# A change to a kernel

A Trainium2 kernel in raw Bass. Each change is traced through the code before it is run; then its result is given, and at the end why.

## The inputs

From the reference program:

~~~python
D_MODEL = 1024
BATCH = 1
SEQ = 256
DEPTH = 2
N_EVEN = (DEPTH + 1) // 2
N_ODD = DEPTH // 2
EPS = 1e-6
ROPE_THETA = 10000.0
D_FF = -(-(8 * D_MODEL) // (3 * 256)) * 256
CONV_WIDTH = D_MODEL // 2
POOL_WIDTH = D_MODEL - CONV_WIDTH
POOL_WINDOWS = (2, 4, 8, 16)
POOL_GROUP = POOL_WIDTH // len(POOL_WINDOWS)
SHORT_CONV_K = 3
EVEN_IN = 3 * CONV_WIDTH + POOL_WIDTH
HEAD_DIM = 64
NSA_WIDTH = D_MODEL // 2
NSA_HEADS = NSA_WIDTH // HEAD_DIM
NSA_KV_GROUPS = 2
GROUP_SIZE = NSA_HEADS // NSA_KV_GROUPS
KV_WIDTH = NSA_KV_GROUPS * HEAD_DIM
CMP_BLOCK = 32
CMP_STRIDE = 16
CMP_HIDDEN = 4 * HEAD_DIM
SEL_BLOCK = 64
N_SELECT = 8
WINDOW = 512
Q_BLOCK = 128
FORCE_SCORE = 1e4
NEG = -1e30
TINY = 1e-30
CONF_WIDTH = D_MODEL - NSA_WIDTH
CONF_K = 31
ODD_PARTS = (NSA_WIDTH, KV_WIDTH, KV_WIDTH, KV_WIDTH, KV_WIDTH, KV_WIDTH, KV_WIDTH,
             3 * NSA_HEADS, 2 * CONF_WIDTH)
ODD_IN = sum(ODD_PARTS)
DEPTH_2 = 1
W_BR = D_MODEL // 2
N_BRANCH = 3
MOBA_BLOCK = 256
def setup_inputs(seed=0):
    out = dict(first_inputs(seed))
    for name, value in second_inputs(seed + 1).items():
        if name != "x":
            out[name + "_2"] = value
    return out
def setup_inputs(seed=0):
    import zlib
    import numpy as np
    out = dict(_drawn_inputs(seed))
    spreads = {}
    factors = {'q_norm': 8.0,
     'k_norm': 8.0,
     'cmp_pos': 5.177,
     'conf_dw_b': 6.494,
     'conf_ln_g': 5.13,
     'conf_ln_b': 8.0,
     'ln_g_2': 8.0,
     'qk_g_2': 8.0,
     'sinks_2': 59.579,
     'rel_bias_2': 3.526}
    for name, (base, spread) in spreads.items():
        noise = np.random.default_rng([zlib.crc32(name.encode()), seed]).standard_normal(out[name].shape)
        drawn = base * np.exp(spread * noise) if base else spread * noise
        out[name] = jnp.asarray(drawn.astype(out[name].dtype))
    for name, factor in factors.items():
        out[name] = (out[name] * factor).astype(out[name].dtype)
    return out
~~~

## The kernel

This version passes the check below. Parts that the changes do not touch are left out, as marked.

~~~python
from contextlib import ExitStack
import numpy as np
import concourse.bass as bass
from concourse import mybir
F32 = mybir.dt.float32
F32R = mybir.dt.float32r
ALU = mybir.AluOpType
ACT = mybir.ActivationFunctionType
AX = mybir.AxisListType
P = 128
T = 256
NT = T // P
D = 1024
KC = D // P
FF = 2816
HD = 64
EPS = 1e-6
NEG = -1e30
TINY = 1e-30
CW = 512
CC = CW // P
WINDOWS = (2, 4, 8, 16)
CONF_K = 31
N_CMP = (T - 32) // 16 + 1
N_BUCKETS = 32
H_TOT = 40
DREL = T + P
# ... lines 28 to 32 left out
V_NORM_MIX, V_NORM_FFN, V_LN2, V_CONV_A, V_POOL_S, V_DWB, V_LNG, V_LNB, V_QK, V_POS = (
    0, 16, 32, 40, 52, 56, 60, 64, 68, 74)
V_ROWS = 106
def constants():
    t = np.arange(T)
    inv = (1.0 / (np.float32(10000.0) ** (np.arange(0, HD, 2, dtype=np.float32) / np.float32(HD)))).astype(np.float32)
# ... lines 39 to 80 left out
    for kv in range(2):
# ... lines 82 to 86 left out
def build(nc, a, out):
    ctx = ExitStack()
    with ctx:
        def sb(name, shape, dt=F32):
            return ctx.enter_context(nc.sbuf_tensor(name + "_sb", shape, dt))
        def sem(name):
            return ctx.enter_context(nc.semaphore(name))
# ... lines 94 to 99 left out
        yhi = sb("yhi", [P, KC, T], F32R)
        ylo = sb("ylo", [P, KC, T], F32R)
        gwhi = sb("gwhi", [P, KC, 24], F32R)
        gwlo = sb("gwlo", [P, KC, 24], F32R)
        ident = sb("ident", [P, P])
        vec = sb("vec", [P, V_ROWS])
        dwv = sb("dwv", [P, CONF_K, CC])
        qk8 = sb("qk8", [P, 6])
        eps = sb("eps", [P, 1])
        nhalf = sb("nhalf", [P, 24])
# ... lines 110 to 120 left out
        ps = ctx.enter_context(nc.psum_tensor("ps", [P, 8, 512], F32))
        scratch = sb("scratch", [P, SCRATCH])
        def carver(start=0):
            at = [start]
            def carve(*shape):
                n = int(np.prod(shape))
                part = scratch[:, at[0]:at[0] + n]
                at[0] += n
                assert at[0] <= SCRATCH, at[0]
                if len(shape) > 1:
                    names = "abcd"[:len(shape)]
                    part = part.rearrange(f"p ({' '.join(names)}) -> p {' '.join(names)}",
                                          **{c: m for c, m in zip(names, shape)})
                return part
# ... lines 135 to 138 left out
        carve = carver()
# ... lines 140 to 144 left out
        carve = carver(NT * D)
# ... lines 146 to 160 left out
        carve = carver(NT * D)
        th = carve(2, 2, T)
        dsq = th.rearrange("p a b t -> p (a b) t")
        zp = carve(CC, T + CONF_K - 1)
        zc = carve(CC, T)
        rstd = carve(T)
        uk = carve(NT, 6, 2, HD)
        cosn = carve(NT, HD // 2)
        sinn = carve(NT, HD // 2)
        causal = carve(T)
        qT = carve(CC, T)
# ... lines 172 to 177 stand in the diff
        kcn = carve(4, 2, 2, HD)[0:N_CMP]
        vcs = carve(2, HD)[0:N_CMP]
        g2 = carve(HD)[0:N_CMP]
        kcT = carve(2, 16)
        seen = carve(NT, N_CMP)
        unseen = carve(NT, N_CMP)
        gwr = carve(KC, 24)
# ... lines 185 to 188 left out
        u_ss = carve(2, NT, 12)
        u_inv = carve(NT, 12)
        kc_ss = carve(3, 2)[0:N_CMP]
        early = carver(scratch_at(carve))
        uq = early(NT, 8, HD)
        usq = early(12, HD)
        rt = early(4, 20, HD // 2)
        gains = early(16, HD)
        hb = early(NT, 24, HD)
# ... lines 198 to 202 left out
        carve = carver()
# ... lines 204 to 218 left out
        carve = carver(SCRATCH - 8 * T)
# ... lines 220 to 222 left out
        bias_dram = nc.dram_tensor("bias_rows_dram", (H_TOT, P, DREL), F32, kind="Internal").ap()
        JOB_START, JOB_TAIL = (3, 1, 1, 1, 0), (1, 1, 1, 10, 1)
        tile_landed = [sem(f"tile_landed{r}") for r in range(RAW)]
        hi_ready, lo_ready, tile_used = sem("hi_ready"), sem("lo_ready"), sem("tile_used")
# ... lines 227 to 248 left out
        silu_ready, gu_ready, gu_hi, gu_lo = sem("silu_ready"), sem("gu_ready"), sem("gu_hi"), sem("gu_lo")
        stored = sem("stored")
        s_ready, s_shifted, p_ready, pT_ready, pT_copied, pv_done, o_copied = (
            sem("s_ready"), sem("s_shifted"), sem("p_ready"), sem("pT_ready"), sem("pT_copied"),
            sem("pv_done"), sem("o_copied"))
        m1_consts, zpad_set, g_hi, g_lo, gates_done, gate_tanh, gate_ready = (
            sem("m1_consts"), sem("zpad_set"), sem("g_hi"), sem("g_lo"), sem("gates_done"), sem("gate_tanh"),
            sem("gate_ready"))
        th_ready, z_ready, conf_step, u_copied, u_squared, u_summed, u_mean, u_root = (
            sem("th_ready"), sem("z_ready"), sem("conf_step"), sem("u_copied"), sem("u_squared"),
            sem("u_summed"), sem("u_mean"), sem("u_root"))
# ... lines 260 to 265 stand in the diff
        kc_copied, kc_step, kc_summed, kc_T, kcT_ready = (
            sem("kc_copied"), sem("kc_step"), sem("kc_summed"), sem("kc_T"), sem("kcT_ready"))
        cs_ready, cs_step, cs_exp, pc_T, pcT_ready, oc_done = (
            sem("cs_ready"), sem("cs_step"), sem("cs_exp"), sem("pc_T"), sem("pcT_ready"), sem("oc_done"))
        fin_w, fin_v, fin_p, oacc_ready, oT_done, oT_hi, oT_lo = (
            sem("fin_w"), sem("fin_v"), sem("fin_p"), sem("oacc_ready"), sem("oT_done"), sem("oT_hi"),
            sem("oT_lo"))
        ln_mm, ln_dev, ln_sq, ln_root, ln_inv, ln_norm, z_silu, z_hi, z_lo = (
            sem("ln_mm"), sem("ln_dev"), sem("ln_sq"), sem("ln_root"), sem("ln_inv"), sem("ln_norm"),
            sem("z_silu"), sem("z_hi"), sem("z_lo"))
# ... lines 276 to 295 left out
        def load_tile(sp, n0, src, i=0):
# ... lines 297 to 300 left out
        def product(dst, l_hi, l_lo, r_hi, r_lo, first, last):
            nc.tensor.matmul(dst, l_hi, r_hi, start=first, stop=False)
            nc.tensor.matmul(dst, l_hi, r_lo, start=False, stop=False)
            return nc.tensor.matmul(dst, l_lo, r_hi, start=False, stop=last)
# ... lines 305 to 307 left out
        def mm_feature(n, bank):
            nc.tensor.wait_ge(lo_ready, n + 1)
            hi, lo = w_parts(n, KC)
# ... lines 311 to 316 left out
        def mm_rows(n, lhs_hi, lhs_lo, k0, first, last, bank=0):
            hi, lo = w_parts(n, 2)
# ... lines 319 to 385 left out
        def ffn_sp(sp, l, n):
            def step(c, i):
# ... lines 388 to 405 left out
        def ffn_dve(dve, l, n):
            def step(c, i):
# ... lines 408 to 423 left out
        def ffn_pe(pe, l, n):
# ... lines 425 to 430 left out
            def step(c, i):
# ... lines 432 to 434 left out
                for t, bank in ((g, b), (g + 1, b + 1)):
                    pe.wait_ge(lo_ready, i * 6 + (t + 1))
                    hi, lo = w_parts(t, KC)
# ... lines 438 to 495 left out
        def group_out(act, g, dst, src=lambda bank: bank):
# ... lines 497 to 514 left out
        for i in range(NT):
            for br in range(2):
                for h in range(8):
                    half = slice((h % 2) * HD, (h % 2) * HD + HD)
                    jobs1.append((qT[half, h // 2, i * P:(i + 1) * P], kT[half, br, h // 4, 0:(i + 1) * P],
                                  causal[:, (1 - i) * P:T], [uk[:, j, 3 + 2 * br, h // 4, :] for j in range(i + 1)],
# ... lines 521 to 528 stand in the diff
            mm_feature(CONF[0][1], 1)
            for t in range(2):
                for half in range(2):
                    n = TOK + 2 * t + half
                    pe.wait_ge(lo_ready, n + 1)
                    hi, lo = w_parts(n, 4)
                    for i in range(NT):
                        tok = slice(i * P, (i + 1) * P)
# ... lines 537 to 544 left out
            hi, lo = w_parts(n, KC)
            for i in range(NT):
                tok = slice(i * P, (i + 1) * P)
                for k in range(KC):
                    mm = product(ps[:, 2 + i, 256:280], hhi[:, k, tok], hlo[:, k, tok], gwhi[:, k, :],
                                 gwlo[:, k, :], k == 0, k == KC - 1)
                for k in range(KC):
                    mm = product(ps[:, 2 + i, 0:256], hhi[:, k, tok], hlo[:, k, tok], hi[:, k, :],
                                 lo[:, k, :], k == 0, k == KC - 1)
            mm.then_inc(tile_used, 1)
            pe.wait_ge(th_ready, 1)
            mm_feature(CONF[1][0], 0)
# ... lines 557 to 572 stand in the diff
                if m in CMP_STEP:
                    r = CMP_STEP.index(m)
                    kv, half = r // 2, r % 2
# ... lines 576 to 600 stand in the diff
                if m == KCT_STEP:
                    pe.wait_ge(kc_step, 5)
                    pe.wait_ge(kc_copied, 2)
                    for g in range(2):
                        mm = nc.tensor.transpose(ps[:, 7, g * 16:g * 16 + N_CMP],
                                                 kcn[:, 3, g, :, :].rearrange("p c d -> p (c d)"),
                                                 ident[0:N_CMP, 0:N_CMP])
                    mm.then_inc(kc_T, 1)
                if m in SC_STEP:
# ... lines 610 to 613 left out
                    for h in range(8):
                        half = slice((h % 2) * HD, (h % 2) * HD + HD)
# ... lines 616 to 632 left out
                if m in OT_STEP:
                    i = OT_STEP.index(m)
                    pe.wait_ge(oacc_ready, i + 1)
                    for c in range(4):
                        mm = nc.tensor.transpose(ps[:, 7, c * P:(c + 1) * P], oacc[:, i, c * P:(c + 1) * P], ident[:, :])
                    mm.then_inc(oT_done, 1)
            def channel_mean(src, bank):
                for c in range(CC):
                    mm = nc.tensor.matmul(ps[:, bank, 0:T], onesd[:, :], src[:, c, :], start=(c == 0),
                                          stop=(c == CC - 1))
                mm.then_inc(ln_mm, 1)
            def out_rows(j, k0, first, last):
# ... lines 645 to 651 stand in the diff
            pe.wait_ge(ln_sq, 1)
            channel_mean(dsq, 5)
            out_rows(1, 2, False, False)
# ... lines 655 to 657 left out
        def flat_part(y, kv):
            return y[:, 2 * kv:2 * kv + 2, :].rearrange("p a t -> p (a t)")[:, 0:16 * 2 * N_CMP]\
                .rearrange("p (j n) -> p j n", j=16)
# ... lines 661 to 678 left out
        def mix1_act(act):
# ... lines 680 to 685 left out
            for t in range(9):
# ... lines 687 to 694 left out
                if t == 5:
                    act.wait_ge(tile_used, TOK + 4)
                    for i in range(NT):
                        nc.scalar.activation(uk[:, i, 0:4, :, :].rearrange("p a g d -> p (a g d)"),
                                             ps[:, 6 + i, :], ACT.Copy).then_inc(u_copied, 1)
                if t == 6:
                    act.wait_ge(tile_used, TOK + 5)
                    for i in range(NT):
                        nc.scalar.activation(uk[:, i, 4:6, :, :].rearrange("p a g d -> p (a g d)"),
                                             ps[:, 2 + i, 0:256], ACT.Copy).then_inc(u_copied, 1)
                        nc.scalar.activation(gth[:, i, :], ps[:, 2 + i, 256:280], ACT.Tanh,
                                             scale=0.5).then_inc(gate_tanh, 1)
                if t == 7:
                    conf_tanh(1)
            act.wait_ge(heads_T, 1)
# ... lines 710 to 747 stand in the diff
                    nc.scalar.activation(kcT[:, :, 0:N_CMP],
                                         ps[:, 7, 0:32].rearrange("p (g n) -> p g n", g=2)[:, :, 0:N_CMP],
                                         ACT.Copy).then_inc(kcT_ready, 1)
                if m in SC_STEP:
                    i = SC_STEP.index(m)
                    act.wait_ge(cs_step, 7 * i + 3)
                    nc.scalar.activation(pc[:, i, :, :], pc[:, i, :, :], ACT.Exp).then_inc(cs_exp, 1)
                if m in PCT_STEP:
# ... lines 756 to 770 left out
            nc.scalar.activation(dsq[:, :, :], zc[:, :, :], ACT.Square).then_inc(ln_sq, 1)
# ... lines 772 to 775 left out
            for c in range(CC):
                nc.scalar.activation(dsq[:, c, :], zc[:, c, :], ACT.Silu, scale=vec[:, V_LNG + c:V_LNG + c + 1],
                                     bias=vec[:, V_LNB + c:V_LNB + c + 1]).then_inc(z_silu, 1)
            act.wait_ge(z_silu, CC)
# ... lines 780 to 785 stand in the diff
            nc.vector.tensor_tensor(gwlo[:, :, :], gwr[:, :, :], gwhi[:, :, :].bitcast(F32),
                                    ALU.subtract).then_inc(g_lo, 1)
            dve.wait_ge(zpad_set, 1)
            dve.wait_ge(half_set, 1)
            def conf_z(pair):
                dve.wait_ge(th_ready, pair + 1)
                dve.wait_ge(tile_used, CONF[pair][1] + 1)
                for f in range(2):
# ... lines 794 to 871 stand in the diff
                nc.vector.reciprocal(rsum[:, 2 * i:2 * i + 2, :], psum_[:, 2 * i:2 * i + 2, :]).then_inc(fin_w, 1)
                dve.wait_ge(fin_w, 4 * i + 1)
                dve.wait_ge(gate_ready, 1)
# ... lines 875 to 886 left out
                for b in range(2):
                    nc.vector.tensor_tensor(heads(ot[:, b, :]), heads(obr[:, i, b, :]), bc(wgt[:, i, 1 + b, :], HD, 2),
                                            ALU.mult).then_inc(fin_v, 1)
                    dve.wait_ge(fin_v, 4 * i + 2 + 2 * b)
                    add = nc.vector.tensor_tensor(oacc[:, i, :], oacc[:, i, :], ot[:, b, :], ALU.add)
                    add.then_inc(fin_v if b == 0 else oacc_ready, 1)
                    if b == 0:
                        dve.wait_ge(fin_v, 4 * i + 3)
            for m in range(-2, 35):
# ... lines 896 to 901 stand in the diff
                if m in SC_STEP:
                    i = SC_STEP.index(m)
                    s, c = pc[:, i, :, :], cst[:, i]
                    dve.wait_ge(cs_ready, i + 1)
                    nc.vector.tensor_tensor(s.rearrange("p (q b) n -> p b q n", b=2),
                                            ps[:, 6:8, 0:4 * N_CMP].rearrange("p b (q n) -> p b q n", q=4),
                                            bc(bc(unseen[:, i, :], 4, 1), 2, 1), ALU.add).then_inc(cs_step, 1)
                    dve.wait_ge(cs_step, 7 * i + 1)
                    nc.vector.tensor_reduce(c[:, 0, :], s, AX.X, ALU.max).then_inc(cs_step, 1)
                    dve.wait_ge(cs_step, 7 * i + 2)
                    nc.vector.tensor_tensor(s, s, bc(c[:, 0, :], N_CMP, 2), ALU.subtract).then_inc(cs_step, 1)
# ... lines 913 to 916 left out
                    nc.vector.tensor_reduce(c[:, 1, :], s, AX.X, ALU.add).then_inc(cs_step, 1)
# ... lines 918 to 921 left out
                if m in FIN_STEP:
                    finish(FIN_STEP.index(m))
                if m in OT_STEP:
                    i = OT_STEP.index(m)
                    dve.wait_ge(oT_hi, i + 1)
                    nc.vector.tensor_tensor(ylo[:, 0:4, i * P:(i + 1) * P],
                                            ps[:, 7, :].rearrange("p (c q) -> p c q", c=4),
# ... lines 929 to 935 stand in the diff
                .then_inc(ln_dev, 1)
            split_lo(dve, OUT1 + 3)
            dve.wait_ge(ln_root, 1)
            nc.vector.reciprocal(rstd[:, :], rstd[:, :]).then_inc(ln_inv, 1)
            dve.wait_ge(ln_inv, 1)
            nc.vector.tensor_tensor(zc[:, :, :], zc[:, :, :], bc(rstd[:, :], CC, 1), ALU.mult).then_inc(ln_norm, 1)
            dve.wait_ge(z_hi, 1)
            nc.vector.tensor_tensor(ylo[:, 4:8, :], dsq[:, :, :], yhi[:, 4:8, :].bitcast(F32),
                                    ALU.subtract).then_inc(z_lo, 1)
# ... lines 945 to 948 left out
        def mix1_pool(pool):
            pool.wait_ge(x_added, 8)
            pool.wait_ge(bias_written, 16)
            nc.gpsimd.memset(zp[:, :, 0:CONF_K - 1], 0.0).then_inc(zpad_set, 1)
            def bc(ap, n, axis):
                return ap.unsqueeze(axis).broadcast_to([*ap.shape[:axis], n, *ap.shape[axis:]])
            def squares_q(i):
                pool.wait_ge(u_copied, i + 1)
                if i:
                    pool.wait_ge(u_summed, 1)
# ... lines 959 to 964 stand in the diff
            def copies(i):
# ... lines 966 to 1001 stand in the diff
                pool.wait_ge(gelu_step, 5 * kv + 2)
                nc.gpsimd.tensor_tensor(hid[:, 3], hid[:, 2], h, ALU.mult).then_inc(gelu_step, 1)
                pool.wait_ge(gelu_tanh, kv + 1)
# ... lines 1005 to 1011 stand in the diff
            nc.gpsimd.tensor_tensor(kcn[:, 2, :, 0, :], raw_kc, bc(g2[:, :], 2, 1), ALU.mult).then_inc(kc_step, 1)
            pool.wait_ge(kc_summed, 1)
            nc.gpsimd.tensor_scalar(kc_ss[:, 1, :], kc_ss[:, 0, :], 1.0 / HD, EPS, ALU.mult, ALU.add)\
                .then_inc(kc_step, 1)
            pool.wait_ge(kc_step, 3)
            nc.gpsimd.tensor_tensor(kc_ss[:, 2, :], kc_ss[:, 1, :], nhalf[0:N_CMP, 0:2], ALU.pow).then_inc(kc_step, 1)
# ... lines 1018 to 1024 stand in the diff
        V_COL = (1024, 5120, 5632, 6144)
        SG_COL = (1536, 6656, 7936)
        MG_COL = 8448
# ... lines 1028 to 1030 left out
        for u in range(5):
            jobs = []
            for hh in range(2):
                for i in range(NT):
                    for h in range(4 * hh, 4 * hh + 4):
                        half = slice((h % 2) * HD, (h % 2) * HD + HD)
# ... lines 1037 to 1072 left out
        for items, u in segments:
# ... lines 1074 to 1106 left out
            if u is not None:
# ... lines 1108 to 1115 left out
                for k, e in enumerate(body):
                    mixed.append(e)
                    if e[0] == "weights":
                        at = spots.index(k) + 1 - start
# ... lines 1120 to 1227 left out
        T_COUNT, at = {}, 0
# ... lines 1229 to 1245 left out
        def blk2_act(act):
# ... lines 1247 to 1250 left out
            for e in order:
                if e[0] == "weights" and e[4] == 0:
                    split_hi(act, e[2] + 2)
                elif e[0] == "empty":
                    kind, who, j, use0, n0, count = e[1]
# ... lines 1256 to 1262 left out
                    elif kind == "kv":
                        act.wait_ge(b_T, before_T(e[1]))
                        act.wait_ge(pv_done, JOB0 + 16 * 3)
                        for i in range(NT):
                            nc.scalar.activation(vb[:, 0, i, 0:2 * HD], ps[:, bank(use0 + i), 2 * HD:4 * HD],
                                                 ACT.Copy).then_inc(b_gated, 1)
                            src = ps[:, bank(use0 + i), 0:2 * HD].rearrange("p (g d) -> p g d", g=2)
# ... lines 1270 to 1298 left out
                elif e[0] == "turn":
                    _, item, use, nt = e
# ... lines 1301 to 1309 left out
                elif e[0] == "job":
                    _, u, m = e
# ... lines 1312 to 1314 left out
                elif e[0] == "group":
                    _, u, hh = e
# ... lines 1317 to 1329 left out
                elif e[0] == "branch":
                    _, b, use = e
# ... lines 1332 to 1352 left out
        def before_T(item):
            mine = "q" if item[0] == "q" else "k"
            last = 0
            for e in order:
                if e[0] == "empty" and e[1] == item:
                    return last
                if e[0] == "turn" and e[1][0][0] == mine:
                    last = T_COUNT[e[2]] + 2
            return last
        def bc(ap, n, axis):
            return ap.unsqueeze(axis).broadcast_to([*ap.shape[:axis], n, *ap.shape[axis:]])
        def blk2_dve(dve):
            dve.wait_ge(sink_landed, 16)
# ... lines 1366 to 1372 stand in the diff
                    q = item[0] == "q"
                    heads = 4 if item[0] == "kv" else 8
                    sq = (q2T if q else k2T)[:, item[1] % 2].rearrange("p c t -> p (c t)")
                    dve.wait_ge(b_squared, 2 * nq + 2)
                    for i in range(NT):
                        nc.vector.tensor_reduce(
                            b_ss[:, nq % 2, 0, i, 0:heads],
                            sq[:, i * 512:i * 512 + heads * HD].rearrange("p (h d) -> p h d", h=heads),
                            AX.X, ALU.add).then_inc(b_summed, 1)
                elif e[0] == "gate":
                    kind, who, j, use0, n0, count = e[1]
# ... lines 1384 to 1387 left out
                elif e[0] == "merge":
                    kind, who, j, use0, n0, count = e[1]
# ... lines 1390 to 1404 left out
                elif e[0] == "job":
                    _, u, m = e
# ... lines 1407 to 1425 left out
        def finish2(dve, b):
            at = {0: 1, 1: 2, 2: 10}[b]
            def step(ins):
# ... lines 1429 to 1482 left out
        def blk2_pool(pool):
            for e in order:
                if e[0] != "sums":
                    continue
                _, item, nq = e
                q = item[0] == "q"
                heads = 4 if item[0] == "kv" else 8
                src = qraw if q else kraw
# ... lines 1491 to 1756 left out
~~~

## The check

Each version is built for the chip and then run in the instruction-level simulator with its race detector on. The run must end, and the outputs must be finite and agree with the reference within bounds. A version can fail by a data race, a semaphore race, a deadlock, NaN or inf, wrong values, a read of memory that it has not written, or a refusal by the build. The simulator fills memory that was never written with NaN and refuses most reads of bytes that still belong to an earlier tile.

## Change 1, to the kernel above

~~~diff
--- before.py
+++ after.py
@@ -172,6 +172,7 @@
         kT = carve(2, 2, T)
         tok2 = carve(2, 2, T)
         flat = carve(2, 16, 2 * N_CMP)
+        hidt = carve(T)[0:2 * N_CMP]
         hid = carve(5, 2, 2 * N_CMP)
         hid2 = carve(2, 2, 2 * N_CMP)
         cw2 = carve(2, 2, HD)
@@ -260,6 +261,7 @@
         u_normed, kv_copied, rope_v, rope_p, heads_T, qT_ready, tok_ready = (
             sem("u_normed"), sem("kv_copied"), sem("rope_v"), sem("rope_p"), sem("heads_T"), sem("qT_ready"),
             sem("tok_ready"))
+        hidt_copied, hid_T, conf_step_p = sem("hidt_copied"), sem("hid_T"), sem("conf_step_p")
         flat_ready, flat_hi, flat_lo, hid_copied, gelu_step, gelu_tanh, w2_done = (
             sem("flat_ready"), sem("flat_hi"), sem("flat_lo"), sem("hid_copied"), sem("gelu_step"),
             sem("gelu_tanh"), sem("w2_done"))
@@ -521,8 +523,8 @@
                                   2 * i + br))
         TOK, CMP, OUT1 = N_MIX1 + 2, N_MIX1 + 9, N_MIX1 + 13
         CONF = ((N_MIX1, N_MIX1 + 1), (N_MIX1 + 7, N_MIX1 + 8))
-        CMP_STEP, GELU_STEP = (-2, 1, 8, 11), (3, 13)
-        W2_STEP, KCT_STEP, SC_STEP, PCT_STEP, OC_STEP = (7, 16), 18, (19, 28), (22, 30), (24, 32)
+        TOK_STEP, FLAT_STEP, CMP_STEP, HT_STEP, GELU_STEP = (-1, 1), (0, 2), (3, 5, 9, 11), (6, 12), (7, 13)
+        W2_STEP, KCT_STEP, SC_STEP, PCT_STEP, OC_STEP = (11, 17), 18, (19, 28), (22, 30), (24, 32)
         FIN_STEP, OT_STEP = (25, 33), (26, 34)
         def mix1_pe(pe):
             mm_feature(CONF[0][0], 0)
@@ -557,16 +559,17 @@
             pe.wait_ge(z_ready, 2)
             mm_feature(CONF[1][1], 1)
             pe.wait_ge(u_copied, 6)
-            for i in range(NT):
-                pe.wait_ge(rope_v, 3 * (i + 1))
-                pe.wait_ge(rope_p, 3 * (i + 1))
-                for c in range(12):
-                    at = (c % 2) * T + i * P
-                    mm = nc.tensor.transpose(ps[:, (4, 5, 6, 7, 2, 3)[c // 2], at:at + P],
-                                             hb[:, i, 2 * c:2 * c + 2, :].rearrange("p h d -> p (h d)"), ident[:, :])
-            mm.then_inc(heads_T, 1)
+            for part, chunks in enumerate((range(4), range(4, 12))):
+                for i in range(NT):
+                    pe.wait_ge(rope_v, 3 * (2 * part + i + 1))
+                    pe.wait_ge(rope_p, 3 * (2 * part + i + 1))
+                    for c in chunks:
+                        at = (c % 2) * T + i * P
+                        mm = nc.tensor.transpose(ps[:, (4, 5, 2, 3, 6, 7)[c // 2], at:at + P],
+                                                 hb[:, i, 2 * c:2 * c + 2, :].rearrange("p h d -> p (h d)"),
+                                                 ident[:, :])
+                mm.then_inc(heads_T, 1)
             pe.wait_ge(qT_ready, 4)
-            pe.wait_ge(tok_ready, 8)
             pe.wait_ge(th_ready, 2)
             pe.wait_ge(z_ready, 4)
             for m in range(-2, 35):
@@ -576,25 +579,32 @@
                     n = CMP + r
                     pe.wait_ge(lo_ready, n + 1)
                     pe.wait_ge(flat_lo, kv + 1)
+                    pe.wait_ge(tok_ready, 8)
                     if r == 2:
-                        pe.wait_ge(hid_copied, 2)
-                        pe.wait_ge(kc_copied, 1)
+                        pe.wait_ge(hidt_copied, 1)
                     hi, lo = w_parts(n, KC)
-                    for hc in range(2):
-                        c = slice(hc * P, hc * P + P)
-                        for k in range(KC):
-                            fh = flat_part(yhi, kv)[:, 8 * half + k, :]
-                            fl = flat_part(ylo, kv)[:, 8 * half + k, :]
-                            mm = product(ps[:, 6 + hc, kv * 32:kv * 32 + 2 * N_CMP], hi[:, k, c], lo[:, k, c],
-                                         fh, fl, half == 0 and k == 0, half == 1 and k == KC - 1)
+                    for k in range(KC):
+                        fh = flat_part(yhi, kv)[:, 8 * half + k, :]
+                        fl = flat_part(ylo, kv)[:, 8 * half + k, :]
+                        mm = product(ps[0:2 * N_CMP, 6, 0:T], fh, fl, hi[:, k, :], lo[:, k, :],
+                                     half == 0 and k == 0, half == 1 and k == KC - 1)
                     mm.then_inc(tile_used, 1)
                 pe_step(pe, jobs1, 0, m) if m <= len(jobs1) else None
+                if m in HT_STEP:
+                    kv = HT_STEP.index(m)
+                    pe.wait_ge(hidt_copied, kv + 1)
+                    if kv:
+                        pe.wait_ge(kc_copied, 1)
+                    for hc in range(2):
+                        mm = nc.tensor.transpose(ps[:, 7, hc * 32:hc * 32 + 2 * N_CMP], hidt[:, hc * P:(hc + 1) * P],
+                                                 ident[0:2 * N_CMP, 0:2 * N_CMP])
+                    mm.then_inc(hid_T, 1)
                 if m in W2_STEP:
                     kv = W2_STEP.index(m)
                     pe.wait_ge(gelu_step, 5 * (kv + 1))
                     for g in range(2):
                         for hc in range(2):
-                            mm = nc.tensor.matmul(ps[0:N_CMP, 6 + kv, 128 + g * HD:128 + (g + 1) * HD],
+                            mm = nc.tensor.matmul(ps[0:N_CMP, 7, 128 * (kv + 1) + g * HD:128 * (kv + 1) + (g + 1) * HD],
                                                   hid2[:, kv, hc, g * N_CMP:(g + 1) * N_CMP], cw2[:, kv, hc, :],
                                                   start=(hc == 0), stop=(hc == 1))
                     mm.then_inc(w2_done, 1)
@@ -645,7 +655,8 @@
                 n = OUT1 + j
                 pe.wait_ge(lo_ready, n + 1)
                 mm_rows(n, yhi, ylo, k0, first, last).then_inc(tile_used, 1)
-            pe.wait_ge(conf_step, CONF_K * CC)
+            pe.wait_ge(conf_step, CONF_K * CC // 2)
+            pe.wait_ge(conf_step_p, CONF_K * CC // 2)
             channel_mean(zc, 6)
             pe.wait_ge(oT_lo, 2)
             out_rows(0, 0, True, False)
@@ -710,38 +721,47 @@
             for b in range(2):
                 nc.scalar.activation(qT[:, 2 * b:2 * b + 2, :].rearrange("p c t -> p (c t)"), ps[:, 4 + b, :],
                                      ACT.Copy, scale=HD ** -0.5).then_inc(qT_ready, 1)
+            act.wait_ge(heads_T, 2)
             for b in range(2):
-                nc.scalar.activation(kT[:, b, :, :].rearrange("p c t -> p (c t)"), ps[:, 6 + b, :],
+                nc.scalar.activation(kT[:, b, :, :].rearrange("p c t -> p (c t)"), ps[:, 2 + b, :],
                                      ACT.Copy).then_inc(qT_ready, 1)
-            for b in range(2):
-                for c in range(2):
-                    nc.scalar.activation(tok2[0:HD, b, c, :], ps[0:HD, 2 + b, c * T:(c + 1) * T],
-                                         ACT.Copy).then_inc(tok_ready, 1)
-                    nc.scalar.activation(tok2[HD:P, b, c, 0:T - 1], ps[HD:P, 2 + b, c * T + 1:(c + 1) * T],
-                                         ACT.Copy).then_inc(tok_ready, 1)
-            for kv in range(2):
-                act.wait_ge(flat_ready, kv + 1)
-                nc.scalar.activation(flat_part(yhi, kv), flat[:, kv, :, :], ACT.Copy).then_inc(flat_hi, 1)
             for m in range(-2, 35):
                 if m in CMP_STEP:
                     split_hi(act, CMP + CMP_STEP.index(m) + 2)
                 act_step(act, jobs1, 0, m)
+                if m in TOK_STEP:
+                    b = TOK_STEP.index(m)
+                    for c in range(2):
+                        nc.scalar.activation(tok2[0:HD, b, c, :], ps[0:HD, 6 + b, c * T:(c + 1) * T],
+                                             ACT.Copy).then_inc(tok_ready, 1)
+                        nc.scalar.activation(tok2[HD:P, b, c, 0:T - 1], ps[HD:P, 6 + b, c * T + 1:(c + 1) * T],
+                                             ACT.Copy).then_inc(tok_ready, 1)
+                if m in FLAT_STEP:
+                    kv = FLAT_STEP.index(m)
+                    act.wait_ge(flat_ready, kv + 1)
+                    nc.scalar.activation(flat_part(yhi, kv), flat[:, kv, :, :], ACT.Copy).then_inc(flat_hi, 1)
+                if m in HT_STEP:
+                    kv = HT_STEP.index(m)
+                    act.wait_ge(tile_used, CMP + 2 * kv + 2)
+                    nc.scalar.activation(hidt, ps[0:2 * N_CMP, 6, 0:T], ACT.Copy).then_inc(hidt_copied, 1)
                 if m in GELU_STEP:
                     kv = GELU_STEP.index(m)
-                    act.wait_ge(tile_used, CMP + 2 * kv + 2)
-                    for hc in range(2):
-                        nc.scalar.activation(hid[:, 0, hc, :], ps[:, 6 + hc, kv * 32:kv * 32 + 2 * N_CMP],
-                                             ACT.Copy).then_inc(hid_copied, 1)
+                    act.wait_ge(hid_T, kv + 1)
+                    nc.scalar.activation(hid[:, 0, :, :],
+                                         ps[:, 7, 0:64].rearrange("p (c n) -> p c n", c=2)[:, :, 0:2 * N_CMP],
+                                         ACT.Copy).then_inc(hid_copied, 1)
+                if m - 1 in GELU_STEP:
+                    kv = GELU_STEP.index(m - 1)
                     act.wait_ge(gelu_step, 5 * kv + 3)
                     nc.scalar.activation(hid[:, 3, :, :], hid[:, 3, :, :], ACT.Tanh,
                                          scale=0.7978845608028654).then_inc(gelu_tanh, 1)
                 if m == W2_STEP[0] + 1:
                     act.wait_ge(w2_done, 1)
-                    nc.scalar.activation(kcn[:, 0, :, 0, :], ps[0:N_CMP, 6, 128:256].rearrange("p (g d) -> p g d", g=2),
+                    nc.scalar.activation(kcn[:, 0, :, 0, :], ps[0:N_CMP, 7, 128:256].rearrange("p (g d) -> p g d", g=2),
                                          ACT.Copy).then_inc(kc_copied, 1)
                 if m == W2_STEP[1] + 1:
                     act.wait_ge(w2_done, 2)
-                    nc.scalar.activation(vcs[:, :, :], ps[0:N_CMP, 7, 128:256].rearrange("p (g d) -> p g d", g=2),
+                    nc.scalar.activation(vcs[:, :, :], ps[0:N_CMP, 7, 256:384].rearrange("p (g d) -> p g d", g=2),
                                          ACT.Copy).then_inc(kc_copied, 1)
                 if m == KCT_STEP:
                     act.wait_ge(kc_T, 1)
@@ -780,6 +800,16 @@
             nc.scalar.activation(yhi[:, 4:8, :], dsq[:, :, :], ACT.Copy).then_inc(z_hi, 1)
             split_hi(act, OUT1 + 4)
             split_hi(act, OUT1 + 5)
+        def conf_tap(engine, ops, step, pair, s):
+            k, c = s // 2, 2 * pair + s % 2
+            src, w = zp[:, c, k:k + T], dwv[:, k, c:c + 1]
+            if k == 0:
+                engine.wait_ge(z_ready, c + 1)
+                ops.tensor_scalar(zc[:, c, :], src, w, vec[:, V_DWB + c:V_DWB + c + 1], ALU.mult,
+                                  ALU.add).then_inc(step, 1)
+            else:
+                engine.wait_ge(step, s - 1)
+                ops.scalar_tensor_tensor(zc[:, c, :], src, w, zc[:, c, :], ALU.mult, ALU.add).then_inc(step, 1)
         def mix1_dve(dve):
             dve.wait_ge(bias_written, 16)
             dve.wait_ge(g_hi, 1)
@@ -794,78 +824,70 @@
                     nc.vector.scalar_tensor_tensor(zp[:, 2 * pair + f, CONF_K - 1:], th[:, pair, f, :], 1.0,
                                                    ps[:, 1, f * T:(f + 1) * T], ALU.add, ALU.mult)\
                         .then_inc(z_ready, 1)
-            conv_at, conf_pair1 = [0], [False]
+            conv_at = [0]
             def conf_taps(count):
                 for _ in range(count):
-                    s = conv_at[0]
-                    if s == CONF_K * CC or (s == CONF_K * CC // 2 and not conf_pair1[0]):
+                    if conv_at[0] == 2 * CONF_K:
                         return
+                    conf_tap(dve, nc.vector, conf_step, 0, conv_at[0])
                     conv_at[0] += 1
-                    pair, k, f = s // (2 * CONF_K), s % (2 * CONF_K) // 2, s % 2
-                    c = 2 * pair + f
-                    src, w = zp[:, c, k:k + T], dwv[:, k, c:c + 1]
-                    if k == 0:
-                        dve.wait_ge(z_ready, c + 1)
-                        nc.vector.tensor_scalar(zc[:, c, :], src, w, vec[:, V_DWB + c:V_DWB + c + 1], ALU.mult,
-                                                ALU.add).then_inc(conf_step, 1)
-                    else:
-                        dve.wait_ge(conf_step, s - 1)
-                        nc.vector.scalar_tensor_tensor(zc[:, c, :], src, w, zc[:, c, :], ALU.mult,
-                                                       ALU.add).then_inc(conf_step, 1)
             def bc(ap, n, axis):
                 return ap.unsqueeze(axis).broadcast_to([*ap.shape[:axis], n, *ap.shape[axis:]])
-            def rope_norm(i):
-                dve.wait_ge(u_squared, 3 * (i + 1))
-                nc.vector.tensor_reduce(u_ss[:, 0, i, :], usq[:, :, :], AX.X, ALU.add).then_inc(u_summed, 1)
+            def rope_norm(part, i):
+                n = 2 * part + i
+                hs = slice(0, 8) if part == 0 else slice(8, 12)
+                dve.wait_ge(u_squared, (1, 2, 4, 6)[n])
+                nc.vector.tensor_reduce(u_ss[:, 0, i, hs], usq[:, hs, :], AX.X, ALU.add).then_inc(u_summed, 1)
                 conf_taps(4)
-                dve.wait_ge(u_root, i + 1)
+                dve.wait_ge(u_root, n + 1)
                 inv = u_inv[:, i, :]
-                nc.vector.tensor_tensor(hb[:, i, 0:8, :], uq[:, i, :, :], bc(inv[:, 0:8], HD, 2),
+                if part == 0:
+                    nc.vector.tensor_tensor(hb[:, i, 0:8, :], uq[:, i, :, :], bc(inv[:, 0:8], HD, 2),
+                                            ALU.mult).then_inc(u_normed, 1)
+                else:
+                    for b in range(2):
+                        for g in range(2):
+                            at = 8 + 4 * b + 2 * g
+                            nc.vector.tensor_scalar(hb[:, i, at:at + 2, :], bc(uk[:, i, 2 + 2 * b, g, :], 2, 1),
+                                                    inv[:, 8 + 2 * b + g:9 + 2 * b + g], None, ALU.mult)\
+                                .then_inc(u_normed, 1)
+                normed = slice(8 * part, 8 * part + 8)
+                dve.wait_ge(u_normed, (1, 3, 8, 13)[n])
+                nc.vector.tensor_tensor(hb[:, i, normed, :], hb[:, i, normed, :], gains[:, normed, :],
                                         ALU.mult).then_inc(u_normed, 1)
-                for b in range(2):
-                    for g in range(2):
-                        at = 8 + 4 * b + 2 * g
-                        nc.vector.tensor_scalar(hb[:, i, at:at + 2, :], bc(uk[:, i, 2 + 2 * b, g, :], 2, 1),
-                                                inv[:, 8 + 2 * b + g:9 + 2 * b + g], None, ALU.mult)\
-                            .then_inc(u_normed, 1)
-                dve.wait_ge(u_normed, 6 * i + 5)
-                nc.vector.tensor_tensor(hb[:, i, 0:16, :], hb[:, i, 0:16, :], gains[:, :, :],
-                                        ALU.mult).then_inc(u_normed, 1)
-                conf_taps(4)
-                dve.wait_ge(u_normed, 6 * i + 6)
-                dve.wait_ge(kv_copied, 2 * (i + 1))
-                if i:
-                    dve.wait_ge(rope_p, 3)
-                x1, x2 = hb[:, i, 0:20, 0:32], hb[:, i, 0:20, 32:64]
-                nc.vector.tensor_tensor(rt[:, 0], x1, bc(cosn[:, i, :], 20, 1), ALU.mult).then_inc(rope_v, 1)
-                nc.vector.tensor_tensor(rt[:, 1], x2, bc(sinn[:, i, :], 20, 1), ALU.mult).then_inc(rope_v, 1)
-                dve.wait_ge(rope_v, 3 * i + 2)
-                dve.wait_ge(rope_p, 3 * i + 2)
-                nc.vector.tensor_tensor(x1, rt[:, 0], rt[:, 1], ALU.subtract).then_inc(rope_v, 1)
+                if part:
+                    dve.wait_ge(kv_copied, 2 * (i + 1))
+                dve.wait_ge(u_normed, (2, 4, 9, 14)[n])
+                hs, w = (slice(0, 8), 8) if part == 0 else (slice(8, 20), 12)
+                x1, x2 = hb[:, i, hs, 0:32], hb[:, i, hs, 32:64]
+                nc.vector.tensor_tensor(rt[:, 0, 0:w], x1, bc(cosn[:, i, :], w, 1), ALU.mult).then_inc(rope_v, 1)
+                nc.vector.tensor_tensor(rt[:, 1, 0:w], x2, bc(sinn[:, i, :], w, 1), ALU.mult).then_inc(rope_v, 1)
+                conf_taps(2)
+                dve.wait_ge(rope_v, 3 * n + 2)
+                dve.wait_ge(rope_p, 3 * n + 2)
+                nc.vector.tensor_tensor(x1, rt[:, 0, 0:w], rt[:, 1, 0:w], ALU.subtract).then_inc(rope_v, 1)
             for t in range(9):
                 split_lo(dve, N_MIX1 + t + 2)
                 if t == 1:
                     conf_z(0)
                 if t >= 1:
-                    conf_taps((0, 3, 7, 7, 7, 7, 7, 5, 5)[t])
+                    conf_taps((0, 3, 7, 7, 0, 0, 2, 0, 0)[t])
+                if t == 4:
+                    rope_norm(0, 0)
+                if t == 5:
+                    rope_norm(0, 1)
                 if t == 7:
-                    rope_norm(0)
-                    rope_norm(1)
+                    rope_norm(1, 0)
+                    rope_norm(1, 1)
             conf_z(1)
-            conf_pair1[0] = True
-            for kv in range(2):
+            def flat_blocks(kv):
                 dve.wait_ge(tok_ready, 4 * kv + 4)
-                dve.wait_ge(u_copied, 6)
                 src = tok2[:, kv, :, :]
                 view = bass.AP(tensor=src.tensor, offset=src.offset,
                                ap=[list(src.ap[0]), [2, 16], [T, 2], [16, N_CMP]])
                 pos = bc(bc(vec[:, V_POS + 16 * kv:V_POS + 16 * kv + 16], 2, 2), N_CMP, 3)
                 nc.vector.tensor_tensor(flat[:, kv, :, :].rearrange("p j (g n) -> p j g n", g=2), view, pos,
                                         ALU.add).then_inc(flat_ready, 1)
-            for kv in range(2):
-                dve.wait_ge(flat_hi, kv + 1)
-                nc.vector.tensor_tensor(flat_part(ylo, kv), flat[:, kv, :, :], flat_part(yhi, kv).bitcast(F32),
-                                        ALU.subtract).then_inc(flat_lo, 1)
             def finish(i):
                 dve.wait_ge(o_copied, 2 * i + 2)
                 dve.wait_ge(p_ready, 16 * i + 16)
@@ -896,6 +918,13 @@
                 if m in CMP_STEP:
                     split_lo(dve, CMP + CMP_STEP.index(m) + 2)
                 dve_step(dve, jobs1, 0, m)
+                if m in TOK_STEP:
+                    flat_blocks(TOK_STEP.index(m))
+                if m - 1 in FLAT_STEP:
+                    kv = FLAT_STEP.index(m - 1)
+                    dve.wait_ge(flat_hi, kv + 1)
+                    nc.vector.tensor_tensor(flat_part(ylo, kv), flat[:, kv, :, :], flat_part(yhi, kv).bitcast(F32),
+                                            ALU.subtract).then_inc(flat_lo, 1)
                 if m == W2_STEP[0] + 2:
                     dve.wait_ge(kc_step, 1)
                     nc.vector.tensor_reduce(kc_ss[:, 0, :], kcn[:, 1, :, 0, :], AX.X, ALU.add).then_inc(kc_summed, 1)
@@ -929,7 +958,7 @@
                                             yhi[:, 0:4, i * P:(i + 1) * P].bitcast(F32),
                                             ALU.subtract).then_inc(oT_lo, 1)
                 conf_taps(2)
-            conf_taps(CONF_K * CC)
+            conf_taps(CONF_K * 2)
             split_lo(dve, OUT1 + 2)
             dve.wait_ge(ln_mm, 1)
             nc.vector.tensor_tensor(zc[:, :, :], zc[:, :, :], bc(ps[:, 6, 0:T], CC, 1), ALU.subtract)\
@@ -959,6 +988,8 @@
                 nc.gpsimd.tensor_tensor(usq[:, 0:8, :], uq[:, i], uq[:, i], ALU.mult).then_inc(u_squared, 1)
             def squares_k(i):
                 pool.wait_ge(u_copied, 5 + i)
+                if i:
+                    pool.wait_ge(u_summed, 3)
                 for b in range(2):
                     k = uk[:, i, 2 + 2 * b, :, :]
                     nc.gpsimd.tensor_tensor(usq[:, 8 + 2 * b:10 + 2 * b, :], k, k, ALU.mult).then_inc(u_squared, 1)
@@ -966,36 +997,52 @@
                 for b in range(2):
                     nc.gpsimd.tensor_copy(hb[:, i, 16 + 4 * b:20 + 4 * b, :].rearrange("p (g c) d -> p g c d", g=2),
                                           bc(uk[:, i, b, :, :], 2, 2)).then_inc(kv_copied, 1)
-            def roots(i):
-                pool.wait_ge(u_summed, i + 1)
-                nc.gpsimd.tensor_scalar(u_ss[:, 1, i, :], u_ss[:, 0, i, :], 1.0 / HD, EPS, ALU.mult, ALU.add)\
+            def roots(part, i):
+                n = 2 * part + i
+                hs = slice(0, 8) if part == 0 else slice(8, 12)
+                pool.wait_ge(u_summed, n + 1)
+                nc.gpsimd.tensor_scalar(u_ss[:, 1, i, hs], u_ss[:, 0, i, hs], 1.0 / HD, EPS, ALU.mult, ALU.add)\
                     .then_inc(u_mean, 1)
-                pool.wait_ge(u_mean, i + 1)
-                nc.gpsimd.tensor_tensor(u_inv[:, i, :], u_ss[:, 1, i, :], nhalf[:, 0:12], ALU.pow).then_inc(u_root, 1)
-            def rope(i):
-                pool.wait_ge(u_normed, 6 * i + 6)
-                pool.wait_ge(kv_copied, 2 * i + 2)
-                x1, x2 = hb[:, i, 0:20, 0:32], hb[:, i, 0:20, 32:64]
-                nc.gpsimd.tensor_tensor(rt[:, 2], x2, bc(cosn[:, i, :], 20, 1), ALU.mult).then_inc(rope_p, 1)
-                nc.gpsimd.tensor_tensor(rt[:, 3], x1, bc(sinn[:, i, :], 20, 1), ALU.mult).then_inc(rope_p, 1)
-                pool.wait_ge(rope_p, 3 * i + 2)
-                pool.wait_ge(rope_v, 3 * i + 2)
-                nc.gpsimd.tensor_tensor(x2, rt[:, 2], rt[:, 3], ALU.add).then_inc(rope_p, 1)
+                pool.wait_ge(u_mean, n + 1)
+                nc.gpsimd.tensor_tensor(u_inv[:, i, hs], u_ss[:, 1, i, hs], nhalf[:, hs], ALU.pow).then_inc(u_root, 1)
+            def rope(part, i):
+                n = 2 * part + i
+                hs, w = (slice(0, 8), 8) if part == 0 else (slice(8, 20), 12)
+                pool.wait_ge(u_normed, (2, 4, 9, 14)[n])
+                if part:
+                    pool.wait_ge(kv_copied, 2 * i + 2)
+                x1, x2 = hb[:, i, hs, 0:32], hb[:, i, hs, 32:64]
+                nc.gpsimd.tensor_tensor(rt[:, 2, 0:w], x2, bc(cosn[:, i, :], w, 1), ALU.mult).then_inc(rope_p, 1)
+                nc.gpsimd.tensor_tensor(rt[:, 3, 0:w], x1, bc(sinn[:, i, :], w, 1), ALU.mult).then_inc(rope_p, 1)
+                pool.wait_ge(rope_p, 3 * n + 2)
+                pool.wait_ge(rope_v, 3 * n + 2)
+                nc.gpsimd.tensor_tensor(x2, rt[:, 2, 0:w], rt[:, 3, 0:w], ALU.add).then_inc(rope_p, 1)
+            conv_at = [0]
+            def taps(count):
+                for _ in range(count):
+                    conf_tap(pool, nc.gpsimd, conf_step_p, 1, conv_at[0])
+                    conv_at[0] += 1
             squares_q(0)
+            roots(0, 0)
+            rope(0, 0)
+            squares_q(1)
+            roots(0, 1)
+            rope(0, 1)
+            pool.wait_ge(u_copied, 3)
+            copies(0)
+            pool.wait_ge(u_copied, 4)
+            copies(1)
             squares_k(0)
-            copies(0)
-            copies(1)
-            roots(0)
-            squares_q(1)
+            roots(1, 0)
+            rope(1, 0)
             squares_k(1)
-            rope(0)
-            roots(1)
-            rope(1)
+            roots(1, 1)
+            rope(1, 1)
             pool.wait_ge(gate_tanh, 2)
             nc.gpsimd.tensor_scalar(gate3[:, :, :], gth[:, :, :], 0.5, 0.5, ALU.mult, ALU.add).then_inc(gate_ready, 1)
             def gelu(kv):
                 h = hid[:, 0]
-                pool.wait_ge(hid_copied, 2 * kv + 2)
+                pool.wait_ge(hid_copied, kv + 1)
                 nc.gpsimd.tensor_tensor(hid[:, 1], h, h, ALU.mult).then_inc(gelu_step, 1)
                 pool.wait_ge(gelu_step, 5 * kv + 1)
                 nc.gpsimd.tensor_scalar(hid[:, 2], hid[:, 1], 0.044715, 1.0, ALU.mult, ALU.add).then_inc(gelu_step, 1)
@@ -1005,7 +1052,9 @@
                 nc.gpsimd.tensor_scalar(hid[:, 4], hid[:, 3], 1.0, 0.5, ALU.add, ALU.mult).then_inc(gelu_step, 1)
                 pool.wait_ge(gelu_step, 5 * kv + 4)
                 nc.gpsimd.tensor_tensor(hid2[:, kv], hid[:, 4], h, ALU.mult).then_inc(gelu_step, 1)
+            taps(12)
             gelu(0)
+            taps(6)
             pool.wait_ge(kc_copied, 1)
             raw_kc = kcn[:, 0, :, 0, :]
             nc.gpsimd.tensor_tensor(kcn[:, 1, :, 0, :], raw_kc, raw_kc, ALU.mult).then_inc(kc_step, 1)
@@ -1018,7 +1067,9 @@
             pool.wait_ge(kc_step, 4)
             nc.gpsimd.tensor_tensor(kcn[:, 3, :, :, :], bc(kcn[:, 2, :, 0, :], 2, 2),
                                     bc(bc(kc_ss[:, 2, :], 2, 2), HD, 3), ALU.mult).then_inc(kc_step, 1)
+            taps(2)
             gelu(1)
+            taps(2 * CONF_K - 20)
         W2 = a["w_in_2"][0].rearrange("(k p) n -> p k n", p=P)
         Q_COL = (0, 2048, 2560, 3072, 7168)
         K_COL = (512, 3584, 4096, 4608, 7680)
@@ -1366,7 +1417,7 @@
             nc.vector.tensor_scalar(nsink[:, 1, :], nsink[:, 0, :], -1.0, None, ALU.mult).then_inc(c_step, 1)
             merges = 0
             for e in order:
-                if e[0] == "weights" and e[4] == 0:
+                if e[0] == "weights" and e[4] == 1:
                     split_lo(dve, e[2] + 2)
                 elif e[0] == "sums":
                     _, item, nq = e
~~~

### Trace

1. Inventory in diff order.
 - New scratch `hidt` ([30, 256] from `carve(T)`). New semaphores `hidt_copied`, `hid_T`, `conf_step_p`. New step tables.
 - PE head transposes split into two parts, with banks (4,5,2,3,6,7).
 - PE compression product now has `flat` as stationary, with output `ps[0:30, 6, 0:256]`. Added transposes go into bank 7, and W2 output moves to bank 7.
 - PE waits on two tap counters.
 - ACT: `kT` comes from banks 2,3. The `tok2` and flat work moves into the m loop, where the `hidt`, `hid` and tanh work also stands.
 - New `conf_tap`. DVE keeps pair 0. `rope_norm(part, i)` runs at t = 4, 5, 7. Flat work moves into the loop.
 - Pool: split `roots` and `rope`, reordered squares, pair 1 taps, and `hid_copied` counted by one.
 - Block 2: DVE `split_lo` fires on `e[4] == 1`.

2. Pool and DVE counters for the norms. Pool increments `u_squared` by 1, 1, 2, 2, giving 1, 2, 4, 6. DVE waits `(1, 2, 4, 6)[n]`. `u_summed` goes 1..4 and pool `roots` waits n+1, so these match. For `usq`, q(1) waits `u_summed` 1 before overwriting 0:8. k(1) waits `u_summed` 3, the part 1 sum of i=0, before overwriting 8:12. k(0) writes columns nobody reads earlier.

3. `u_normed`: n=0 gives 1 then 2; n=1 gives 3, 4; n=2 adds four to reach 8, then 9; n=3 reaches 13, 14. The waits (1,3,8,13) and (2,4,9,14) agree on both engines. The gains slices 0:8 and 8:16 cover exactly the 16 heads.

4. Does losing `dve.wait_ge(rope_p, 3)` expose `rt` or `hb`? DVE writes only `rt` 0 and 1, Pool only 2 and 3. Before DVE writes x1 it waits `rope_p` 3n+2, so Pool has read x1. Before Pool writes x2 it waits `rope_v` 3n+2, so DVE has read x2. Different n touch different tokens or heads. The removed wait guarded no bytes shared by the two engines.

5. Copies of heads 16:24: `copies(i)` runs after `u_copied` 3 or 4, when `uk[:, i, 0:4]` is written. `squares_k(i)` waits 5+i for kind 4. Part 1 rope on heads 8:20 waits `kv_copied` 2i+2 on both engines. PE reads heads 20:24 after `rope_p` 9 or 12, which Pool posts after that wait. Ordered.

6. Can DVE at t=4 deadlock? It needs `uq`, made from tiles TOK and TOK+1, i.e. N_MIX1+2 and +3. DVE has already split through N_MIX1+6 at that point. PE can therefore reach those tiles, and Pool needs only `u_copied` 1. The exact ACT step of the `uq` copy is in lines left out, but the later copies sit at t=5 and 6. No cycle appears. At t=7 part 1 needs TOK+4 = N_MIX1+6, also split long before.

7. PE transposes. Part 0 waits rope counts 3 and 6, part 1 waits 9 and 12. Chunks 0..3 are q in banks 4,5; 4..7 are k in 2,3; 8..11 are tokens in 6,7. ACT reads q after `heads_T` 1, k after 2 from `2 + b`, tokens from `6 + b`. Is bank 2 or 3 still being read by the gate Tanh when PE writes it? `u_copied` 6 precedes the last Tanh, so it is not enough. `rope_v` 9 comes from DVE after its t=7 `split_lo`, which needs ACT's t=7 split, issued after the t=6 Tanh on ACT's strict FIFO. The body of the split is left out, but the earlier version leaned on the same chain. That chain closes it.

8. With `tok_ready` 8 no longer awaited before the loop, banks 6,7 stay in use by ACT until m=1. The first loop writer of bank 6 is the compression at m=3, after `pe.wait_ge(tok_ready, 8)`. Bank 7 is first written at m=6, later on PE. The earlier kernel kept compression results in 6,7 from m=-2 on, so jobs leave those banks alone. Banks 2..5 are released by `qT_ready` 4, banks 0,1 by `z_ready` 4.

9. Flat chain: m=-1 tokens and `flat_blocks(0)`; m=0 ACT hi; m=1 DVE lo(0) and block 1; m=2 hi(1); m=3 lo(1). PE needs lo 1 at m=3 and lo 2 at m=9. Tile splits CMP+2..CMP+5 occur at m=3,5,9,11. PE reads CMP and CMP+1 at 3 and 5, already split at t=7 and 8. Each wait points to an earlier step or to the same one.

10. Compression shape: lhsT is [128, 30], rhs is [128, 256], output is [30, 256], 1 KiB of a 2 KiB bank. The transposed product is right for `hidt`. Start is at half 0, k 0; no other group opens in bank 6 between m=3 and m=5. The kv=1 overwrite at m=9 waits `hidt_copied` 1. `hidt` itself is rewritten at m=12, after ACT took `hid_T` 1 at m=7.

11. Bank 7, whose conflicts the Trainium skill (PSUM page) counts by bank and quadrant, not address.
 - HT(0) at m=6, ACT read at m=7, W2(0) at m=11 after `gelu_step` 5, which follows that read.
 - ACT reads 128:256 at m=12; HT(1) waits `kc_copied` 1.
 - ACT read at m=13; W2(1) at m=17 waits `gelu_step` 10; ACT reads 256:384 at m=18.
 - KCT waits `kc_copied` 2. Accumulation pairs close before another start clears the bits. The `hid` copy reads columns 0:30 and 32:62, all written.

12. Is m=12 a cycle? PE waits `hidt_copied` 2 and `kc_copied` 1. ACT produces both at m=12, needing tile CMP+3 and `w2_done` 1, both from PE m=11. No cycle. Pool's `kc_summed` wait is met by DVE m=13, which needs only `kc_step` 1. ACT at m=14 waits `gelu_step` 8, behind Pool's kc work and two taps; to reach that count Pool needs nothing from ACT m=14. Completes.

13. Taps. For Pool s=0,1 the waits are `z_ready` 3 and 4; s=2 waits step 1, s=61 waits 60. Pool count 12+6+2+42 = 62; DVE stops at 62. PE waits 62 on each, matching `CONF_K * CC // 2` = 62. Each channel is now single-engine, and `zc` is next touched after `ln_mm`, which follows both waits. Operands are SBUF only, so Pool has no PSUM access. Whether Pool accepts `scalar_tensor_tensor` the Trainium skill does not say.

14. `gains` is read at t=4 instead of t=7; its load and the guard are in lines left out. DVE has passed `g_hi` beforehand, and ACT and SP waits are unseen. Scratch grows by 1 KiB per partition; the total cannot be formed.

15. Block 2: PE needs `lo_ready` n+1 at tile n, and DVE now produces it at tile n-2's second entry, still well ahead. This needs every tile to have an entry with `e[4] == 1`; the construction is left out.

16. Weighing: no printed fault was found. The riskiest new access is PE writing banks 6 and 7 while ACT still drains tokens, closed by `pe.wait_ge(tok_ready, 8)`. Residual risks are the Pool instruction's legality, the scratch total and the block 2 entry. The version is expected to pass.

Verdict before the run: it passes the check (chance of passing: 75 in 100).

### Result

The version was refused by the build.

~~~text
ValueError: I-479: Engine Pool is invalid for TensorScalarPtr instruction. Must be DVE. A scalar_tensor_tensor runs only on the Vector engine (DVE), and the compiler refuses the program. Use nc.vector.scalar_tensor_tensor
  line 1589, in _: mix1_pool(pool)
  line 1055, in mix1_pool: taps(12)
  line 1023, in taps: conf_tap(pool, nc.gpsimd, conf_step_p, 1, conv_at[0])
  line 812, in conf_tap: ops.scalar_tensor_tensor(zc[:, c, :], src, w, zc[:, c, :], ALU.mult, ALU.add).then_inc(step, 1)
~~~

## Trying a fix

The message refuses `scalar_tensor_tensor` on Pool. The change's `taps(12)` calls `conf_tap(pool, nc.gpsimd, conf_step_p, 1, conv_at[0])`; taps 0 and 1 have k == 0 and take `tensor_scalar`, so tap 2 is the first to reach the refused call. Step 13 left this legality open. A repair that keeps pair 1 on Pool can be built from instructions that Pool already runs here: a `tensor_tensor` multiply by the broadcast weight, then a `tensor_tensor` add, with a wait between them. The product needs room: `th[:, 0]` is read last before `z_ready` 2 and, as `dsq`, written again after `ln_mm`. Two increments per tap make 124, so the PE count changes too. Returning the taps to the Vector engine would undo the aim.

~~~diff
--- before.py
+++ after.py
@@ -657,5 +657,5 @@
                 mm_rows(n, yhi, ylo, k0, first, last).then_inc(tile_used, 1)
             pe.wait_ge(conf_step, CONF_K * CC // 2)
-            pe.wait_ge(conf_step_p, CONF_K * CC // 2)
+            pe.wait_ge(conf_step_p, CONF_K * CC)
             channel_mean(zc, 6)
             pe.wait_ge(oT_lo, 2)
@@ -1021,5 +1021,15 @@
             def taps(count):
                 for _ in range(count):
-                    conf_tap(pool, nc.gpsimd, conf_step_p, 1, conv_at[0])
+                    s = conv_at[0]
+                    k, f = s // 2, s % 2
+                    c = 2 + f
+                    if k == 0:
+                        pool.wait_ge(z_ready, c + 1)
+                    prod = th[:, 0, f, :]
+                    nc.gpsimd.tensor_tensor(prod, zp[:, c, k:k + T], dwv[:, k, c:c + 1].broadcast_to([P, T]),
+                                            ALU.mult).then_inc(conf_step_p, 1)
+                    base = zc[:, c, :] if k else vec[:, V_DWB + c:V_DWB + c + 1].broadcast_to([P, T])
+                    pool.wait_ge(conf_step_p, 2 * s + 1)
+                    nc.gpsimd.tensor_tensor(zc[:, c, :], prod, base, ALU.add).then_inc(conf_step_p, 1)
                     conv_at[0] += 1
             squares_q(0)
~~~

Pool now runs only `tensor_tensor` for its taps. The add of tap s waits 2s + 1, which also covers the add of tap s - 2, so both `prod` and `zc` are ordered; 62 taps end at 124, the PE count. No scratch is added. Remaining risks are a left-out use of the `th` bytes, the `gains` load and the block 2 split entries, none reached by the first build. A pass is more likely than not. Chance of passing: 74 in 100.

The patched version passed the check.

The run confirms that the check accepts the patched version, in the simulator and not on a chip. It cures the fault: all 62 pair 1 taps stay on Pool, at the price of two instructions per tap. That `dsq` is written again only "after `ln_mm`" rests on a left-out wait, which the text before the run states as fact; the pass reports no race there. The reuse of `prod` is not ordered by the wait named there, since the wait for 2s + 1 stands after the multiply of tap s. It is ordered by the tap before: the add of tap s - 1 waits for 2s - 1, which counts the add of tap s - 2, and the multiply of tap s is issued after that wait. `conf_tap` still takes an engine, though only the Vector engine now calls it.

## Why change 1 failed

The deciding rule comes from the build's message: this fused instruction is a Vector engine one. Before the change, `conf_taps` issued both tap forms through `nc.vector` for every channel, so no tap could meet the rule. The helper's `ops` parameter removed that protection for pair 1.

On a chip. The build refuses this version, so no program exists and nothing reaches a chip.

The trace in hindsight. The deciding gap is in step 13. It checked counts and memories, left the legality of `scalar_tensor_tensor` on Pool open, and step 16 let the pass forecast stand with it as a residual risk. The printed code showed a reason for doubt. The old taps issued `nc.vector.scalar_tensor_tensor`, while the printed Pool code used `tensor_scalar`, `tensor_tensor`, `tensor_copy` and `memset`. That was evidence for suspicion, though the printed code alone does not state the build's rule.

Step 12 also understated the Pool work before `gelu(1)`: `taps(6)` stands there beside the kc work and `taps(2)`. Those six taps wait on nothing from the ACT step in question, so its finding of no cycle is unaffected. The refused build did not test the ordering claims; the patched version, which keeps the other parts of the change, ran and passed. The 62-tap counts in step 13 are correct for the failing code. Its sentence that `zc` is next touched after `ln_mm` is false: `channel_mean(zc, 6)` reads `zc` before it posts `ln_mm`. That read stands behind both tap waits, so no hazard follows from it.

To carry over. When a change moves an operation to another engine, especially through a helper that takes the engine as a parameter, check each branch's instruction for that engine as well as its operands. A `scalar_tensor_tensor` on `nc.gpsimd` is refused; work that is to stay on Pool can be issued as a separate multiply and add, here with a wait between them because the add reads the product.
